# A change to a kernel

A Trainium2 kernel in Tile. Each change is traced through the code before it is run; then its result is given, and at the end why.

## The inputs

From the reference program:

~~~python
D_MODEL = 1024
BATCH = 1
SEQ = 512
DEPTH = 1
CHUNK = 64
N_MEM = 256
EPS = 1e-6
NEG_INF = -1e30
N_NORMS = 6
BRANCH_DIM = D_MODEL // 2
N_BRANCH = 3
HEAD_DIM = 64
A_Q_HEADS = BRANCH_DIM // HEAD_DIM
A_KV_HEADS = 2
A_GROUP = A_Q_HEADS // A_KV_HEADS
A_Q_DIM = A_Q_HEADS * HEAD_DIM
A_KV_DIM = A_KV_HEADS * HEAD_DIM
WINDOW = 128
WINDOW_CHUNKS = WINDOW // CHUNK
ATT_BLOCK = 128
SGU_CHUNK = 128
SGU_GROUPS = 4
SGU_DIM = BRANCH_DIM
SGU_GROUP_DIM = SGU_DIM // SGU_GROUPS
POOL_WINDOWS = (2, 4, 8, 16)
POOL_GROUPS = 4
POOL_DIM = BRANCH_DIM
POOL_GROUP_DIM = POOL_DIM // POOL_GROUPS
IN_SIZES = (A_Q_DIM, A_KV_DIM, A_KV_DIM, SGU_DIM, SGU_DIM, POOL_DIM, N_BRANCH * D_MODEL)
IN_DIM = A_Q_DIM + 2 * A_KV_DIM + 2 * SGU_DIM + POOL_DIM + N_BRANCH * D_MODEL
MEM_HEADS = 4
MEM_HEAD_DIM = 128
MEM_DIM = MEM_HEADS * MEM_HEAD_DIM
D_FF = 4 * D_MODEL
kernel_name = "hybrid_gated_parallel_streaming_trunk"
_drawn_inputs = setup_inputs
def setup_inputs(seed: int = 0) -> dict:
    key = jax.random.key(seed)
    ks = jax.random.split(key, 20)
    f32 = jnp.float32
    def dense(k, shape, fan_in):
        return jax.random.normal(k, shape, f32) * (fan_in ** -0.5)
    return {
        "x": jax.random.normal(ks[0], (BATCH, SEQ, D_MODEL), f32),
        "mem": jax.random.normal(ks[1], (BATCH, N_MEM, D_MODEL), f32),
        "g_norm": 1.0 + 0.1 * jax.random.normal(ks[2], (DEPTH, N_NORMS, D_MODEL), f32),
        "g_mem": 1.0 + 0.1 * jax.random.normal(ks[3], (DEPTH, D_MODEL), f32),
        "w_in": dense(ks[4], (DEPTH, D_MODEL, IN_DIM), D_MODEL),
        "attn_sinks": 0.5 * jax.random.normal(ks[5], (DEPTH, A_Q_HEADS), f32),
        "w_spatial": dense(ks[6], (DEPTH, SGU_GROUPS, SGU_CHUNK, SGU_CHUNK), SGU_CHUNK),
        "b_spatial": 1.0 + 0.1 * jax.random.normal(ks[7], (DEPTH, SGU_GROUPS, SGU_CHUNK), f32),
        "g_sgu": 1.0 + 0.1 * jax.random.normal(ks[8], (DEPTH, SGU_DIM), f32),
        "w_pool": dense(ks[9], (DEPTH, POOL_GROUPS, POOL_GROUP_DIM, POOL_GROUP_DIM), POOL_GROUP_DIM),
        "pool_scale": 1.0 + 0.1 * jax.random.normal(ks[10], (DEPTH, POOL_DIM), f32),
        "w_branch": dense(ks[11], (DEPTH, N_BRANCH, BRANCH_DIM, D_MODEL), BRANCH_DIM),
        "w_out": dense(ks[12], (DEPTH, D_MODEL, D_MODEL), D_MODEL),
        "w_q_mem": dense(ks[13], (DEPTH, D_MODEL, MEM_DIM), D_MODEL),
        "w_kv_mem": dense(ks[14], (DEPTH, D_MODEL, 2 * MEM_DIM), D_MODEL),
        "w_o_mem": dense(ks[15], (DEPTH, MEM_DIM, D_MODEL), MEM_DIM),
        "w_up": dense(ks[16], (DEPTH, D_MODEL, D_FF), D_MODEL),
        "w_down": dense(ks[17], (DEPTH, D_FF, D_MODEL), D_FF),
    }
def setup_inputs(seed=0):
    import zlib
    import numpy as np
    out = dict(_drawn_inputs(seed))
    spreads = {}
    factors = {'attn_sinks': 23.983}
    for name, (base, spread) in spreads.items():
        noise = np.random.default_rng([zlib.crc32(name.encode()), seed]).standard_normal(out[name].shape)
        drawn = base * np.exp(spread * noise) if base else spread * noise
        out[name] = __import__('jax').numpy.asarray(drawn.astype(out[name].dtype))
    for name, factor in factors.items():
        out[name] = (out[name] * factor).astype(out[name].dtype)
    return out
~~~

## The kernel

This version passes the check below. Parts that the changes do not touch are left out, as marked.

~~~python
import math
from contextlib import ExitStack
import numpy as np
import concourse.bass as bass
import concourse.tile as tile
from concourse import mybir
from concourse._compat import with_exitstack
F32 = mybir.dt.float32
F32R = mybir.dt.float32r
AF = mybir.ActivationFunctionType
ALU = mybir.AluOpType
AX = mybir.AxisListType
P = 128
D = 1024
S = 512
NT = S // P
KD = D // P
HALF = 256
M = 256
EPS = 1e-6
NEG = -8e30
NSLOT, NHALF, NBIG = 27, 9, 8
NRING = 6
WARM = 10
NKVQ = 6
LAG = 2
FILL0 = 2
AHEAD = 4
UPK, UP0 = 4, 5
NPAIR = (2, 4, 4, 4)
FIRST = (0, 4, 12, 20, 28)
T_SV = 0
T_SU = T_SV + 4
T_PC = T_SU + 4
T_GATE = T_PC + 4
T_BR = T_GATE + 24
T_OUT = T_BR + 12
T_QM = T_OUT + 8
T_KM = T_QM + 4
T_VM = T_KM + 4
T_OM = T_VM + 4
T_UP = T_OM + 4
T_DN = T_UP + 32
N_W = T_DN + 32
C_ID, C_MA, C_M0, C_RC = 0, 128, 384, 640
C_N = 672
V_G, V_GM, V_PS = 0, 48, 56
V_N = 60
@with_exitstack
def trunk(ctx: ExitStack, tc: tile.TileContext, wkvq, xT, xt0, memT, wst, cst, vec, rows, wsp, wpl, out):
    nc = tc.nc
    tn = ctx.enter_context(tc.tile_pool(name="tn", bufs=1))
    per = ctx.enter_context(tc.tile_pool(name="per", bufs=1))
    wp = ctx.enter_context(tc.tile_pool(name="wp", bufs=1))
    sl = ctx.enter_context(tc.tile_pool(name="sl", bufs=1))
    p1 = ctx.enter_context(tc.tile_pool(name="p1", bufs=1, space=bass.MemoryType.PSUM))
    cp = ctx.enter_context(ExitStack())
    pp = cp.enter_context(tc.tile_pool(name="pp", bufs=7, space=bass.MemoryType.PSUM))
    cs = per.tile([P, C_N], F32, name="cs")
    vc = per.tile([P, 64], F32, name="vc")[:, :V_N]
    ident = cs[:, C_ID:C_ID + P]
    ones = tn.tile([P, 1], F32, name="ones")
    tn.tile([P, 112], F32, name="fill")
    mhalf = tn.tile([P, 4], F32, name="mhalf")
    def slot(name, dt=F32, shape=None):
        return sl.tile(shape or [P, S], dt, name=name, tag="slot", bufs=NSLOT)
    late, extra = [], []
    def half(name):
        return late[1].tile([P, HALF], F32, name=name, tag="half", bufs=NHALF)
    def tiny(name, bufs=3):
        return tn.tile([P, 4], F32, name=name, tag=name, bufs=bufs)
    def pair(name, shape=None):
        return slot(name + "h", F32R, shape), slot(name + "l", F32R, shape)
    def pair_of(pool, name):
        return tuple(pool.tile([P, S], F32R, name=name + z, tag="act", bufs=2 * KD) for z in "hl")
    nbank = [0]
    def bank(name="ps"):
        nbank[0] += 1
        return (pp if nbank[0] % 8 else p1).tile([P, 512], F32, name=name, tag="ps" if nbank[0] % 8 else "t0")
    keep = tc.keep_in_program_order
    def mm(*args, **kw):
        keep(nc.tensor.matmul(*args, **kw))
    def turn(o, i):
        keep(nc.tensor.transpose(o, i, ident))
    wdma = {}
    nparts = [0]
    def parts_of(name, shape=None, at=0):
        nparts[0] += 1
        more = nparts[0] % (NRING + len(extra))
        pool, n = (extra[more], 1) if more < len(extra) else (wp, NRING)
        got = [pool.tile([P, 1024 + P], F32R, name=f"w{c}{name}", tag=f"w{c}", bufs=n) for c in ("hi", "lo")]
        if at is None:
            return got
        got = [z[:, at:at + 1024] for z in got]
        return tuple(z.rearrange("p (a b) -> p a b", a=shape[1]) if shape else z for z in got)
    nraw = [0]
    def wraw(i):
        nraw[0] += 1
        pool = late[0] if len(extra) > 1 and nraw[0] % 2 else wp
        return pool.tile([P, 1024], F32, name=f"wraw{i}", tag="wraw", bufs=2)
    def wtile(i, fence=(), at=0):
        raw, (hi, lo) = wraw(i), parts_of(i, None, at)
        wdma[i] = nc.sync.dma_start(raw, wst[i]).ins
        with ExitStack() as c:
            for ins in fence:
                c.enter_context(tc.issue_after(ins))
            split(hi, lo, raw)
        return hi, lo
    def after(i, dst, src):
        with tc.issue_after(wdma[i]):
            nc.sync.dma_start(dst, src)
    def free(ins):
        return ins
    def split(hi, lo, src, order=free):
        return (order(nc.scalar.copy(hi, src)).ins,
                order(nc.vector.tensor_tensor(lo, src, hi.bitcast(F32), op=ALU.subtract)).ins)
    def split_scaled(hi, lo, src, g, order=free):
        order(nc.scalar.activation(hi, src, AF.Identity, scale=g))
        order(nc.vector.scalar_tensor_tensor(lo, src, g, hi.bitcast(F32), op0=ALU.mult, op1=ALU.subtract))
    def mm3(o, a, b, first, last):
        mm(o, lhsT=a[0], rhs=b[0], start=first, stop=False)
        mm(o, lhsT=a[0], rhs=b[1], start=False, stop=False)
        mm(o, lhsT=a[1], rhs=b[0], start=False, stop=last)
    def blk(w, j, n=P):
        return tuple(z[:, j * n:(j + 1) * n] for z in w)
    def cut(act, lo, hi):
        return tuple(z[:, lo:hi] for z in act)
    def halfcut(hf):
        return hf * HALF, (hf + 1) * HALF
    def gemm(w, act, j0, nk, ps, lo=0, hi=S):
        for k in range(nk):
            mm3(ps, blk(w, j0 + k), cut(act[k], lo, hi), k == 0, k == nk - 1)
    def sqacc(sacc, src, first, n, eng=None, order=free):
        if first:
            order(nc.scalar.activation(sacc, src, AF.Square))
        else:
            sq = half("sq") if n == HALF else slot("sq")
            order(nc.scalar.activation(sq, src, AF.Square))
            order((eng or nc.vector).tensor_tensor(sacc, sacc, sq, op=ALU.add))
    class Rstd:
        def __init__(self, sacc, n, dim=D):
            self.t = n // P
            ps = bank()
            for i in range(self.t):
                mm(ps[:, i:i + 1], lhsT=sacc[:, i * P:(i + 1) * P], rhs=ones, start=True, stop=True)
            ms, self.rs = tiny("ms"), tiny("rs", 4)
            nc.vector.tensor_scalar(ms[:, :self.t], ps[:, :self.t], 1.0 / dim, EPS, op0=ALU.mult, op1=ALU.add)
            nc.gpsimd.tensor_tensor(self.rs[:, :self.t], ms[:, :self.t], mhalf[:, :self.t], op=ALU.pow)
        def spread(self):
            ps = bank()
            for i in range(self.t):
                mm(ps[:, i * P:(i + 1) * P], lhsT=self.rs[:, i:i + 1].broadcast_to([P, P]), rhs=ident,
                   start=True, stop=True)
            return ps[:, :self.t * P]
        def copied(self):
            n = self.t * P
            t = half("rb") if n == HALF else slot("rb")
            self.end = nc.vector.tensor_copy(t, self.spread()).ins
            return t
    with ExitStack() as c1:
        a = c1.enter_context(tc.tile_pool(name="a", bufs=1))
        def whole(name, dt=F32, shape=None):
            return a.tile(shape or [P, 4, HALF], dt, name=name, tag="s", bufs=8)
        rows2 = [a.tile([P, 2, S], F32, name=f"xr{i}", tag="wq", bufs=4) for i in range(4)]
        prob = {0: whole("s0")}
        warm, ps = slot("warm"), bank()
# ... lines 167 to 173 left out
        sink = tn.tile([P, 8], F32, name="sink")
        raw = [(a.tile([P, 4 * S], F32, name=f"rawk{k}", tag="y", bufs=4) if 1 < k < 6 else wraw(f"k{k}"), *parts_of(f"k{k}"))
# ... lines 176 to 186 left out
        for k in range(KD):
            split_scaled(*xg[k], x0[k], vc[:, V_G + k:V_G + k + 1], keep)
            for lo, hi in pieces if not k else [(0, NKVQ * P)]:
                r, h, l = (z[:, lo:hi] for z in raw[k])
                split(h, l, r, keep)
            if k:
                sqacc(sacc, x0[k - 1], k == 1, S, order=keep)
        sqacc(sacc, x0[KD - 1], False, S, order=keep)
        def block(i, w=None, fence=()):
            ps = bank()
            gemm(w or wtile(i, fence), xg, 0, KD, ps)
            return ps
        def scaled(ps, name):
            t = slot(name)
            nc.vector.tensor_tensor(t, ps, rb0, op=ALU.mult)
            return t
# ... lines 203 to 211 left out
        def slot1(name, dt=F32, shape=None):
            return a.tile(shape or [P, S], dt, name=name, tag="slot1", bufs=4)
        kk = slot1("kh", F32R), slot1("kl", F32R)
        split(*kk, scaled(pk, "ks"))
        vh, vl = (slot1(z, F32R, [P, NT, P]) for z in ("vh", "vl"))
        q = []
        for b in range(4):
            q.append(pair(f"q{b}"))
            qend = split(*q[b], scaled(pq[b], f"qs{b}"))
        vs = scaled(pv, "vs")
        def quad(name, dt=F32R):
            return a.tile([P, 4, S], dt, name=name, tag="y", bufs=4)
        yah, yal = quad("yah"), quad("yal")
        nsink = tn.tile([P, 8], F32, name="nsink")
# ... lines 226 to 230 left out
        def products(n):
            ks = max(n - 1, 0) * P
            ps = {(h, bp): bank() for bp in range(2) for h in range(2)}
            for b in range(4):
                for x, y, z in ((0, 0, 0), (0, 1, 1), (1, 0, 2)):
                    for h in range(2):
                        r = slice(h * 64, (h + 1) * 64)
                        mm(ps[h, b // 2][:, b % 2 * 256:(b % 2 + 1) * 256], lhsT=q[b][x][r, n * P:(n + 1) * P],
                           rhs=kk[y][r, ks:ks + 256], start=z == 0, stop=z == 2)
            for h in range(2):
                raws[2 * n + h] = [ps[h, bp] for bp in range(2)]
# ... lines 242 to 260 left out
        def normalised(i):
            es, den, rd = stats[i]
            with tc.high_priority():
                nc.vector.tensor_tensor(den, den, es, op=ALU.add)
                nc.vector.reciprocal(rd, den)
                if i >= len(units) - 2:
                    nc.vector.tensor_tensor(prob[i], prob[i], rd.unsqueeze(2).broadcast_to([P, 4, HALF]), op=ALU.mult)
                    return
            for b in range(4):
                z = prob[i][:, b, :]
                nc.scalar.activation(z, z, AF.Identity, scale=rd[:, b:b + 1])
        def turned(i):
            n, h = units[i]
            ptr[i] = tuple(whole(f"t{i}{z}", F32R, [P, 2, S]) for z in "hl")
            for kb in range(2 if n else 1):
                pt = bank()
                for b in range(4):
                    turn(pt[:, b * P:(b + 1) * P], prob[i][:, b, kb * P:(kb + 1) * P])
                with tc.high_priority():
                    ends[i] = split(*(z[:, kb, :] for z in ptr[i]), pt)
        def mixed(i):
            n, h = units[i]
            r = slice(h * 64, (h + 1) * 64)
            ks = max(n - 1, 0)
            po = bank()
            nb = 2 if n else 1
            for kb in range(nb):
                mm3(po, (vh[:, ks + kb, :], vl[:, ks + kb, :]), tuple(z[:, kb, :] for z in ptr[i]), kb == 0, kb == nb - 1)
            po4 = po[r].rearrange("p (b i) -> p b i", b=4)
            split(yah[r, :, n * P:(n + 1) * P], yal[r, :, n * P:(n + 1) * P], po4)
        def fence(j):
            i = j - FILL0 - AHEAD
            if i >= 0:
                return exps[min(i, len(exps) - 1)], maxed[min(i, len(exps) - 1)]
            return qend if j > 1 else ()
        ssv = tn.tile([P, NT], F32, name="ssv")
        vn, wsv = [], []
        def vgate(t):
            if not wsv:
                wsv.extend(wtile(T_SV + i, fence(8 + i)) for i in range(4))
            ps = bank()
            for k in range(KD):
                mm3(ps, cut(xg[k], t * P, (t + 1) * P), blk(wsv[k // 2], k % 2, 512), k == 0, k == KD - 1)
            vn.append(ps)
        def vgelu(t):
            gv = slot1(f"gv{t}")
            nc.scalar.activation(gv, vn[t], AF.Gelu_apprx_tanh, scale=r0.rs[:, t:t + 1])
            nc.scalar.activation(slot("sq"), gv, AF.Square, accum_out=ssv[:, t:t + 1])
            vn[t] = gv
        c, u = quad("c", F32), quad("u", F32)
        def into(z, g, i, j):
            nc.vector.tensor_tensor(z[:, g, :], block(i, None, fence(j)), rb0, op=ALU.mult)
# ... lines 313 to 327 left out
        for i in range(len(units) + LAG):
            if i == 0:
                for _ in range(FILL0):
                    fill.pop(0)()
            if i < len(units):
                if i % 2 == 0:
# ... lines 334 to 337 left out
            if i >= LAG:
                turned(i - LAG)
            fill.pop(0)()
            if i == 0:
                pt = bank()
                for n in range(NT):
                    turn(pt[:, n * P:(n + 1) * P], vs[:, n * P:(n + 1) * P])
                split(vh, vl, pt.rearrange("p (n c) -> p n c", n=NT))
            if i >= LAG:
                mixed(i - LAG)
# ... lines 348 to 367 left out
        def sub(o, p, q):
            nc.vector.tensor_tensor(o, p, q, op=ALU.subtract)
        def add(o, p, q):
            nc.vector.tensor_tensor(o, p, q, op=ALU.add)
        def mul(o, p, q):
            nc.vector.tensor_tensor(o, p, q, op=ALU.mult)
        def each(y):
            return [tuple(z[:, b, :] for z in y) for b in range(4)]
        ys = {0: each((yah, yal))}
        ncr = tn.tile([P, NT], F32, name="nrs")
        nc.vector.tensor_scalar_mul(ncr, r0.rs, -1.0)
        xs = {i: tuple(whole(f"x{i}{z}", F32R) for z in "hl") for i in (5, 7, 6, 3)}
        def quarters(j):
            lo, hi = rows2[j], rows2[2 + j]
            with tc.issue_after(exps[-1]):
                for i in range(2):
                    for r, k in ((lo, 2 * j + i), (hi, 4 + 2 * j + i)):
                        nc.scalar.activation(r[:, i, :], r[:, i, :], AF.Identity, scale=vc[:, V_G + k:V_G + k + 1])
            a0, a1, b0, b1 = lo[:, :, :HALF], lo[:, :, HALF:], hi[:, :, :HALF], hi[:, :, HALF:]
            def cast(i, src, sign=None):
                h, l = (z[:, 2 * j:2 * j + 2, :] for z in xs[i])
                if sign:
                    split_scaled(h, l, src, sign)
                else:
                    split(h, l, src)
            sub(b1, b1, a1)
            cast(5, b1)
            sub(a1, a0, a1)
            cast(7, a1)
            add(a0, a0, b1)
            cast(6, a0, -1.0)
            sub(b0, a0, b0)
            cast(3, b0)
        def block_of(i, j, tb):
            t = slice(tb * P, (tb + 1) * P)
            if i in xs:
                return tuple(z[:, j, t] for z in xs[i])
            hf, k = {1: (0, j), 2: (0, 4 + j), 4: (1, 4 + j)}[i]
            return tuple(z[:, hf * HALF + tb * P:hf * HALF + (tb + 1) * P] for z in xg[k])
        wq, sg, acc, pss = {}, {}, {}, {}
        def quarter(n, ab, of="wq"):
            got = []
            for pp in range(2):
                t = (a.tile([P, 1024], F32, name=f"wq{ab}", tag="wq", bufs=4) if of == "wq" else wraw(f"q{ab}"))
                nc.sync.dma_start(t, wst[T_GATE + 8 * n + 2 * ab + pp])
                got.append(t)
            return got
        def gathered(n):
            wq[0], wq[1] = quarter(n, 0), quarter(n, 1)
        def plus(q, n, ab):
            for pp in range(2):
                nc.gpsimd.dma_start(q[pp], wst[T_GATE + 8 * n + 2 * ab + pp], accum_op=ALU.add)
        def gready(n, i):
# ... lines 421 to 439 left out
            for pp in range(2):
                w = parts_of(f"g{i}")
                split(*w, src[pp])
                ws.append(w)
            if i == 5:
# ... lines 445 to 449 left out
        GROUP = {1: "y", 6: "y", 7: "y", 4: "y", 5: "z", 3: "z", 2: "x"}
        AT = {1: (0, 0), 2: (0, 0), 6: (0, 1), 3: (0, 1), 7: (1, 1), 4: (1, 0)}
# ... lines 452 to 481 left out
        def bunit(n, cc, t, ws):
            ps = bank()
            for b in range(4):
                mm3(ps, cut(ys[n][b], t * P, (t + 1) * P), cut(ws[b // 2], b % 2 * 512, b % 2 * 512 + 512), b == 0, b == 3)
            if n == 0:
                acc[t, cc] = slot(f"acc{t}{cc}")
                nc.scalar.copy(acc[t, cc], ps)
            else:
                z = sg[t, cc]
                mul(z, z, ps)
                add(acc[t, cc], acc[t, cc], z)
        def bready(n, cc):
            return [wtile(T_BR + 4 * n + 2 * cc + p) for p in range(2)]
        def spatial():
            yb = quad("ybh"), quad("ybl")
            ys[1] = each(yb)
            for g in range(4):
                ps = bank()
                for n in range(NT):
                    mm(ps[:, n * P:(n + 1) * P], lhsT=vn[n][:, g * P:(g + 1) * P], rhs=wsT[:, g, :], start=True, stop=True)
                t = slot(f"sp{g}")
                nc.vector.tensor_tensor(t.rearrange("p (n i) -> p n i", n=NT), ps.rearrange("p (n i) -> p n i", n=NT),
                                        bsp[:, g:g + 1, :].broadcast_to([P, NT, P]), op=ALU.add)
                mul(t, t, u[:, g, :])
                split(*ys[1][g], t)
        def pooled():
            ps = [bank() for _ in range(4)]
            for g in range(4):
                mm(ps[g], lhsT=wpool[:, g, :], rhs=c[:, g, :], start=True, stop=True)
            yc = quad("ych"), quad("ycl")
            ys[2] = each(yc)
            for g in range(4):
                split_scaled(*ys[2][g], ps[g], vc[:, V_PS + g:V_PS + g + 1])
# ... lines 515 to 531 left out
        G = [1, 5, 2, 6, 7, 4, 3]
        steps = [("B", 0, 0), ("B", 0, 1), ("S",), ("P",)] + [("G", 0, i) for i in G] + [("G", 1, i) for i in G] + [
            ("B", 1, 0), ("B", 1, 1)] + [("G", 2, i) for i in G] + [("E", 0), ("E", 1)]
        got = {}
        def prepare(st):
            if st == ("B", 0, 1):
                quarters(0)
                for t in range(NT):
                    nc.vector.scalar_tensor_tensor(vn[t], vn[t], rsv[:, t:t + 1], gsg, op0=ALU.mult, op1=ALU.mult)
            if st == ("S",):
                quarters(1)
                gathered(0)
            if st[0] == "B":
                return bready(*st[1:])
            if st[0] == "G":
                return gready(*st[1:])
            if st[0] == "E":
                return bready(2, st[1])
        for n in range(-2, len(steps)):
            if n + 2 < len(steps):
                got[n + 2] = prepare(steps[n + 2])
            if n < 0:
                continue
            st = steps[n]
            if st[0] == "B":
                for t in range(NT):
# ... lines 558 to 562 left out
            if st[0] == "G":
                gproduct(*st[1:], got[n])
        e = got[len(steps) - 2], got[len(steps) - 1]
        for t, cc in ((0, 0), (0, 1), (1, 0), (1, 1), (2, 0), (3, 0), (2, 1), (3, 1)):
            bunit(2, cc, t, e[cc])
            if (t, cc) == (2, 0):
                merged(0)
    late.append(ctx.enter_context(tc.tile_pool(name="late", bufs=1)))
    x, xend = {}, {}
    def gvec(i, k):
        return vc[:, V_G + i * KD + k:V_G + i * KD + k + 1]
    def rstd(ss, name):
        ms, rs = tiny("ms")[:, 0:1], tiny(name, NT)[:, 0:1]
        nc.vector.scalar_tensor_tensor(ms, ss[:, 0:1], EPS, ss[:, 1:2], op0=ALU.add, op1=ALU.add)
        nc.gpsimd.tensor_tensor(rs, ms, mhalf[:, 0:1], op=ALU.pow)
        return rs
    def squares(ss, c, src):
        nc.scalar.activation(slot("sq"), src, AF.Square, scale=1.0 / 32, accum_out=ss[:, c:c + 1])
    def residual(t, ss, yg):
        rs = rstd(ss, "ry")
        for c in range(2):
            xend[t] = nc.vector.scalar_tensor_tensor(x[t][c], yg[c], rs, x[t][c], op0=ALU.mult, op1=ALU.add).ins
    def factor(t):
        ss = tiny("sx")
        for c in range(2):
            squares(ss, c, x[t][c])
        return rstd(ss, "rx")
# ... lines 590 to 603 left out
    with ExitStack() as c2:
        m = c2.enter_context(tc.tile_pool(name="m", bufs=1))
        late.append(m)
        def big(name, dt=F32, shape=None):
            return m.tile(shape or [P, 4, HALF], dt, name=name, tag="big", bufs=NBIG)
# ... lines 609 to 612 left out
        def fetched(k):
            mt[k] = half(f"mt{k}")
            nc.gpsimd.dma_start(mt[k], memT[k * P:(k + 1) * P, :])
        def memory(k):
            if k + 4 < KD:
                fetched(k + 4)
            split_scaled(*mx[k], mt[k], vc[:, V_GM + k:V_GM + k + 1])
            sqacc(ssm, mt[k], k == 0, M, nc.gpsimd)
        for k in range(4):
            fetched(k)
        def grow(name, at):
            g = big(name, F32, [P, 1024])
            nc.gpsimd.dma_start(g, rows[0:1, at:at + 1024].broadcast_to([P, 1024]))
            return g
# ... lines 627 to 629 left out
        def projected(c, t):
            ps = bank()
            for k in range(KD):
                mm3(ps, cut(mg[k], t * P, (t + 1) * P), blk(wout[c, k // 2], k % 2, 512), k == 0, k == KD - 1)
            if c == 0:
                sss[t] = tiny("sy", NT)
            squares(sss[t], c, ps)
            ygs[t, c] = slot("yg") if c else yg0[t // 2][:, t % 2, :]
            mul(ygs[t, c], ps, g1[:, c * 512:(c + 1) * 512])
            if c:
                residual(t, sss[t], (ygs[t, 0], ygs[t, 1]))
        xm = [pair_of(m, f"xm{k}") for k in range(KD)]
        for c in range(2):
            for p in range(4):
                wout[c, p] = wtile(T_OUT + 4 * c + p)
            if not c:
                extra.append(late[0])
# ... lines 647 to 666 left out
        def keys(h):
            ps = bank()
            gemm(wtile(T_KM + h, (), 16), mx, 0, KD, ps[:, :M], 0, M)
            t = half("kt")
            nc.vector.tensor_tensor(t, ps[:, :M], rbm, op=ALU.mult)
            kend.append(split(*(z[:, h % 2, :] for z in km[h // 2]), t))
        by_channel(0, xm, 2)
        for h in range(4):
# ... lines 675 to 679 left out
        rsc = [tn.tile([P, NT], F32, name=f"rsc{i}") for i in range(2)]
# ... lines 681 to 684 left out
        def act(name, shape=None, dt=F32R):
            return m.tile(shape or [P, S], dt, name=name, tag="act", bufs=2 * KD)
        def queries(*hs):
            w, ps = [wtile(T_QM + h) for h in hs], [bank() for h in hs]
            for k in range(KD):
                for z, p in zip(w, ps):
                    mm3(p, blk(z, k), xm[k], k == 0, k == KD - 1)
            for h, p in zip(hs, ps):
                qm[h] = pair(f"qm{h}")
                qend[h] = split(*qm[h], p)
        def mscores(h):
            sx[h] = [bank() for _ in range(2)]
# ... lines 697 to 710 left out
        def values(t):
            if not wvm:
                wvm.extend(wtile(T_VM + i, ()) for i in range(4))
            ps = bank()
            for k in range(KD):
                mm3(ps, cut(mx[k], t * P, (t + 1) * P), blk(wvm[k // 2], k % 2, 512), k == 0, k == KD - 1)
            vm[t] = pair(f"vm{t}")
            split_scaled(*vm[t], ps, rm.rs[:, t:t + 1])
        def mturned(h):
            for kb in range(2):
                pt = bank()
                for t in range(NT):
                    turn(pt[:, t * P:(t + 1) * P], sx[h][t // 2][:, t % 2, kb * P:(kb + 1) * P])
                ptm[h, kb] = (act(f"p{h}{kb}h"), act(f"p{h}{kb}l")) if h < 2 else pair(f"p{h}{kb}")
                split(*ptm[h, kb], pt)
        def mmixed(h):
            po = bank()
            for kb in range(2):
                mm3(po, cut(vm[kb], h * P, (h + 1) * P), ptm[h, kb], kb == 0, kb == 1)
            om[h] = act(f"om{h}h"), act(f"om{h}l")
            oend[h] = split(*om[h], po)
        values(0)
        for h in range(3):
# ... lines 734 to 736 left out
        queries(3)
        wom = {i: wtile(T_OM + i, qend[1 + i // 2]) for i in (0, 2)}
        mscores(2)
        mturned(0)
# ... lines 741 to 747 left out
        g3 = grow("g3", 3080)
        xf = [pair(f"xf{k}") for k in range(KD)]
        wom.update({i: wtile(T_OM + i, oend[0]) for i in (1, 3)})
        pso = {}
        def attention(t, p):
            if p == 0:
                pso[t] = [bank() for _ in range(2)]
            for c in range(2):
                for h in range(2 * p, 2 * p + 2):
                    mm3(pso[t][c], cut(om[h], t * P, (t + 1) * P), blk(wom[2 * c + p], h % 2, 512), h == 0, h == 3)
            if p == 0:
                return
            ss, yg = tiny("sy", NT), big(f"yo{t}", F32, [P, 2, S])
            for c in range(2):
                squares(ss, c, pso[t][c])
                mul(yg[:, c, :], pso[t][c], g3[:, c * 512:(c + 1) * 512])
            residual(t, ss, (yg[:, 0, :], yg[:, 1, :]))
        attention(0, 0)
        mmixed(2)
        mmixed(3)
        attention(1, 0)
        attention(0, 1)
        attention(1, 1)
        attention(2, 0)
        attention(2, 1)
        by_channel(0, xf, 4)
        attention(3, 0)
        attention(3, 1)
    with ExitStack() as c3:
        f = c3.enter_context(tc.tile_pool(name="f", bufs=1))
        dr = c3.enter_context(tc.tile_pool(name="dr", bufs=1, space=bass.MemoryType.DRAM))
        rel = {}
        def sub(o, p, q):
            nc.vector.tensor_tensor(o, p, q, op=ALU.subtract)
        def add(o, p, q):
            nc.vector.tensor_tensor(o, p, q, op=ALU.add)
        def block_of(i):
            r = i // 2
            if r not in rel:
                rel[r] = f.tile([P, 2, S], F32, name=f"r{r}", tag="r", bufs=5)
            return rel[r]
        def relu2(ps, i, lo, hi):
            z = block_of(i)[:, i % 2, lo:hi]
            nc.scalar.activation(z, ps[:, :hi - lo], AF.Relu)
            nc.scalar.activation(z, z, AF.Square)
        def whole(name):
            return f.tile([P, 1024], F32, name=name, tag="q", bufs=4)
        qs = {}
        def tiles_of(g, ab):
            n = NPAIR[g] // 2
            at = T_DN + FIRST[g] + (2 * ab[0] + ab[1]) * n
            return range(at, at + n)
        def loads(g, *quarters):
            for ab in quarters:
                qs[g, ab] = []
                for pp, i in enumerate(tiles_of(g, ab)):
                    q = wraw(f"q{ab}") if ab[0] else whole(f"q{ab[0]}{ab[1]}")
                    qs[g, ab].append(q)
                    wdma[i] = nc.sync.dma_start(q, wst[i]).ins
                    if ab == (0, 1):
                        nc.gpsimd.dma_start(q, wst[tiles_of(g, (1, 1))[pp]], accum_op=ALU.add)
        wup = [wtile(T_UP + i, oend[2 + i // 2] if i < 4 else (), 16) for i in range(UP0)]
        pss = [bank() for _ in range(UPK)]
        for k in range(KD):
            for j in range(UPK):
                mm3(pss[j][:, :HALF], blk(wup[j], k), cut(xf[k], 0, HALF), k == 0, k == KD - 1)
        for i in range(UPK):
            relu2(pss[i], i, 0, HALF)
        by_channel(1, xf, 4)
        for j in range(UPK, UP0):
            ps = bank()
            gemm(wup[j], xf, 0, KD, ps[:, :HALF], 0, HALF)
            relu2(ps, j, 0, HALF)
        loads(0, (0, 0), (0, 1))
        pools = {"t0": p1}
        def held(name):
            return pools.get(name, pools.get("")).tile([P, 512], F32, name=name, tag=name)
        for j in range(UP0):
            ps = held("t0") if j == UP0 - 1 else bank()
            gemm(wup[j], xf, 0, KD, ps[:, :HALF], HALF, S)
            relu2(ps, j, HALF, S)
        cp.close()
        pools[""] = c3.enter_context(tc.tile_pool(name="p3", bufs=1, space=bass.MemoryType.PSUM))
        extra.append(f)
        xd = dr.tile([S, D], F32, name="xd")
        for t in range(NT):
            for c in range(2):
                nc.sync.dma_start(xd[t * P:(t + 1) * P, c * 512:(c + 1) * 512], x[t][c])
        rq, rq32 = (tn.tile([P, NT], F32, name=z) for z in ("rq", "rq32"))
        for t in range(NT):
            rx = factor(t)
            nc.vector.tensor_tensor(rq[:, t:t + 1], rx, rx, op=ALU.mult)
        nc.vector.tensor_scalar_mul(rq32, rq, 1.0 / 32)
        def up(i, w):
            ps = held("t0")
            gemm(w, xf, 0, KD, ps)
            relu2(ps, i, 0, S)
        xs = {5: [cut(xf[j], HALF, S) for j in range(4)]}
        def quarters():
            def joined(hf, c, t):
                for j in range(4):
                    h, l = cut(xf[4 * c + j], *halfcut(hf))
                    add(t[:, j, :], h.bitcast(F32), l.bitcast(F32))
                return t
            def room(name, tag, bufs):
                return f.tile([P, 4, HALF], F32, name=name, tag=tag, bufs=bufs)
            def new(i):
                h, l = (f.tile([P, 4, HALF], F32R, name=f"xs{i}{z}", tag="xs", bufs=6) for z in "hl")
                xs[i] = [(h[:, j, :], l[:, j, :]) for j in range(4)]
                return h, l
            def seventh(src):
                h, l = new(7)
                z = slot("xs7", F32R)
                xs[7][0] = z[:, :HALF], z[:, HALF:]
                split(*xs[7][0], src[:, 0, :])
                split(h[:, 1:, :], l[:, 1:, :], src[:, 1:, :])
            f.tile([P, 112], F32, name="shift", tag="shift", bufs=1)
            a21, a22 = joined(1, 0, room("x21", "s", 2)), joined(1, 1, room("x22", "q", 4))
            sub(a22, a22, a21)
            a11 = joined(0, 0, room("x11", "q", 4))
            sub(a21, a11, a21)
            seventh(a21)
            add(a11, a11, a22)
            split_scaled(*new(6), a11, -1.0)
            for j in range(4):
                for part in cut(xf[4 + j], *halfcut(0)):
                    sub(a11[:, j, :], a11[:, j, :], part.bitcast(F32))
            split(*new(3), a11)
            def last():
                for j in range(4):
                    split(*xs[5][j], a22[:, j, :])
            return last
        def two_ready(i):
            w0, w1 = (wraw(T_UP + i + j) for j in range(2))
            for j, w in enumerate((w0, w1)):
                nc.sync.dma_start(w, wst[T_UP + i + j])
            r, l = slice(0, 512), slice(512, 1024)
            got = {}
            def cast(p, src, part, at):
                got[p] = cut(part, at, at + 512)
                split(*got[p], src)
            part = [z[:, :1056].rearrange("p (a b) -> p a b", a=2)[:, :, :512] for z in parts_of("u1", None, None)]
            split(*part, w0.rearrange("p (a b) -> p a b", a=2))
            got[2], got[1] = (tuple(z[:, n, :] for z in part) for n in range(2))
            add(w0[:, l], w0[:, l], w1[:, l])
            part = parts_of("u5", None, None)
            cast(5, w0[:, l], part, 16)
            add(w1[:, l], w1[:, l], w1[:, r])
            add(w0[:, l], w0[:, l], w1[:, r])
            cast(6, w0[:, l], part, 640)
            part = parts_of("u7")
            split(*part, w1)
            got[3], got[7] = cut(part, 0, 512), cut(part, 512, 1024)
            add(w0[:, r], w0[:, l], w0[:, r])
            cast(4, w0[:, r], parts_of("u4", None, None), 16)
            return got
        def two(i, ws):
            z = block_of(i)
            c11, c12, c21, c22 = (z[:, c, h * HALF:(h + 1) * HALF] for h in range(2) for c in range(2))
            xa = {1: [cut(xf[k], 0, HALF) for k in range(4)], 2: [cut(xf[4 + k], 0, HALF) for k in range(4)],
                  4: [cut(xf[4 + k], HALF, S) for k in range(4)], **xs}
            y, x2, z5 = (held(n)[:, :HALF] for n in (("v0", "t1")[i // 2 % 2], "t0", "v1"))
            def one(p, ps):
                first = p in (1, 2, 5)
                for k in range(4):
                    w1, a1 = blk(ws[p], k), xa[p][k]
                    for n, (q1, q2) in enumerate(((0, 0), (0, 1), (1, 0))):
                        mm(ps, lhsT=w1[q1], rhs=a1[q2], start=first and k == 0 and n == 0, stop=k == 3 and n == 2,
                           skip_group_check=not first)
            one(1, y)
            nc.scalar.copy(c11, y)
            one(5, z5)
            nc.scalar.copy(c22, z5)
            one(2, x2)
            add(c11, c11, x2)
            nc.scalar.activation(c11, c11, AF.Relu)
            nc.scalar.activation(c11, c11, AF.Square)
            one(6, y)
            nc.scalar.copy(c12, y)
            one(3, z5)
            add(c12, c12, z5)
            def seventh():
                one(7, y)
                add(c22, c22, y)
                nc.scalar.activation(z[:, 1, :], z[:, 1, :], AF.Relu, scale=-1.0)
                nc.scalar.activation(z[:, 1, :], z[:, 1, :], AF.Square)
            def fourth():
                one(4, y)
                nc.scalar.activation(c21, y, AF.Relu)
                nc.scalar.activation(c21, c21, AF.Square)
            return seventh, fourth
        acc, sums = {}, {}
        def halves(g, a):
            at = FIRST[g] + a * NPAIR[g]
            return tuple([rel[(at + j) // 2][:, :, h * HALF:(h + 1) * HALF] for j in range(0, NPAIR[g], 2)] for h in range(2))
        def parts(g, src, name):
            act = parts_of(f"a{name}", [P, 4, HALF])
            for j, z in enumerate(src):
                hi, lo = (z[:, 2 * j:2 * j + 2, :] for z in act)
                if name == 6:
                    split_scaled(hi, lo, z, -1.0)
                else:
                    split(hi, lo, z)
            return act
        def ready(g, i):
            def new(name):
                t = f.tile([P, 4, HALF], F32, name=name, tag="s", bufs=2)
                sums[g, name] = [t[:, j:j + 2, :] for j in range(0, NPAIR[g], 2)]
                return sums[g, name]
            def each(op, *of):
                for z in zip(*of):
                    op(*z)
            def plus(ab, of):
                for q, i in zip(qs[g, ab], tiles_of(g, of)):
                    nc.gpsimd.dma_start(q, wst[i], accum_op=ALU.add)
            a0, a1 = halves(g, 0)
            if i == 1:
                first, second = a0, (0, 0)
# ... lines 966 to 979 left out
            if i == 2:
                first, second = b0, (1, 0)
            if i in (2, 3):
                loads(g, second)
            act, ws = parts(g, first, i), []
            if i == 5:
                each(add, first, first, a0)
                each(sub, new("s3"), a0, a1)
            for q in qs[g, second]:
                w = parts_of(f"b{i}")
                split(*w, q)
                ws.append(w)
            if i in (1, 5, 6):
                plus((0, 0), {1: (0, 1), 5: (1, 1), 6: (1, 0)}[i])
            return act, ws
        BANKS = {1: "y", 7: "y", 6: "y", 4: "y", 5: "z", 3: "z", 2: "y"}
        ADDED = {1: ((0, 0, 1),), 6: ((0, 1, -1),), 7: ((1, 1, -1),), 4: ((1, 0, 1),),
                 5: ((1, 1, -1),), 3: ((0, 1, -1),), 2: ((0, 0, 1),)}
        banks = {}
        def product(g, i, act, ws, between=None):
            for tb in range(2):
                name = BANKS[i] + str(tb)
                new = i in (1, 5, 2)
                if new:
                    banks[name] = held(name)
                ps = banks[name]
                for j in range(NPAIR[g]):
                    if between and tb and not j:
                        between[0]()
                    w1, w2 = tuple(z[:, j, tb * P:(tb + 1) * P] for z in act), cut(ws[j // 2], j % 2 * 512, j % 2 * 512 + 512)
                    for n, (q1, q2) in enumerate(((0, 0), (0, 1), (1, 0))):
                        mm(ps, lhsT=w1[q1], rhs=w2[q2], start=new and j == 0 and n == 0,
                           stop=j == NPAIR[g] - 1 and n == 2, skip_group_check=not new)
                for hf, c, sign in ADDED[i]:
                    if (hf, c, tb) not in acc:
                        acc[hf, c, tb] = slot(f"c{hf}{c}{tb}")
                        nc.scalar.activation(acc[hf, c, tb], ps, AF.Identity, scale=float(sign))
                    else:
                        (add if sign > 0 else sub)(acc[hf, c, tb], acc[hf, c, tb], ps)
            if between:
                between[1]()
        xt, gy, eh = {}, [], []
        def down(act, ws):
            finish = None
            for t in range(NT):
                hf, tb = divmod(t, 2)
                got, last = [], t == NT - 1
                order = keep if t >= NT - 2 else free
                for lo, hi in ((0, 512), (512, 896), (896, 1024)) if last else ((0, 512), (512, 1024)):
                    n, c = hi - lo, lo // 512
                    ps = held(("v0", "v1", "y0", "y1", "z0", "z1", "t0", "t1", "v0")[2 * t + len(got)])[:, :n]
                    for j in range(4):
                        mm3(ps, cut(act[j], t * P, (t + 1) * P), cut(ws[j], lo, hi), j == 0, j == 3)
                    yv = acc[hf, c, tb][:, lo - 512 * c:hi - 512 * c]
                    if hi == D:
                        gain(t, got[0], order)
                    order(nc.vector.tensor_tensor(yv, yv, ps, op=ALU.add))
                    s2 = tiny("s2")[:, 0:1]
                    nc.scalar.activation(slot("sq")[:, :n], yv, AF.Square, scale=rq32[:, t:t + 1], accum_out=s2)
                    got.append((lo, hi, yv, slot("yg")[:, :n], s2))
                    if finish and lo == 0:
                        finish()
                finish = ended(t, got, order)
            finish()
        def gain(t, part, order):
            lo, hi, yv, yg, _ = part
            c = lo // 512
            order(nc.vector.scalar_tensor_tensor(yg, yv, rq[:, t:t + 1], gy[c][:, lo - 512 * c:hi - 512 * c],
                                                 op0=ALU.mult, op1=ALU.mult))
        def ended(t, got, order):
            rs, ms = tiny("rst", 2)[:, 0:1], tiny("m2")[:, 0:1]
            order(nc.vector.scalar_tensor_tensor(ms, got[0][4], EPS, got[1][4], op0=ALU.add, op1=ALU.add))
            gain(t, got[1], order)
            if len(got) > 2:
                m2, ms = ms, tiny("m2")[:, 0:1]
                order(nc.vector.tensor_tensor(ms, got[2][4], m2, op=ALU.add))
            nc.gpsimd.tensor_tensor(rs, ms, mhalf[:, 0:1], op=ALU.pow)
            if len(got) > 2:
                gain(t, got[2], order)
            def finish():
                for lo, hi, yv, yg, _ in got:
                    order(nc.vector.scalar_tensor_tensor(yv, yg, rs, xt[t][:, lo:hi], op0=ALU.mult, op1=ALU.add))
                    if hi % 512 == 0:
                        hf, tb = divmod(t, 2)
                        nc.sync.dma_start(out[t * P:(t + 1) * P, hi - 512:hi], acc[hf, hi // 512 - 1, tb])
            return finish
        steps = [("M", 0, 1), ("U", 5), ("M", 0, 5), ("V", 6), ("M", 0, 6), ("M", 0, 7), ("M", 0, 3)]
        for g in range(1, 4):
            u = FIRST[g] + 4
            steps += [("V", u), ("M", g - 1, 4), ("M", g - 1, 2), ("V", u + 2), ("M", g, 1), ("V", u + 4), ("M", g, 5), ("V", u + 6),
                      ("M", g, 6), ("M", g, 7), ("M", g, 3)]
        steps += [("M", 3, 4), ("M", 3, 2)]
        steps += [("D",)]
        def prepare(st):
            if st[0] == "U":
                return wtile(T_UP + st[1])
            if st[0] == "V":
                return two_ready(st[1])
            if st[0] == "D":
                gy.extend(slot(f"gy{c}") for c in range(2))
                for c in range(2):
                    nc.sync.dma_start(gy[c], rows[0:1, 1032 + c * 512:1032 + (c + 1) * 512].broadcast_to([P, 512]))
                ws = [wtile(T_DN + FIRST[4] + j) for j in range(4)]
                for t in range(NT):
                    xt[t] = whole(f"xt{t}")
                    nc.sync.dma_start(xt[t], xd[t * P:(t + 1) * P, :])
                return ws
            if st[0] == "M":
                g, i = st[1:]
                got = ready(g, i)
                if i == 4 and g < 3:
                    loads(g + 1, (0, 0), (0, 1))
                return got
        got, rest = {}, None
        for n in range(2):
            got[n] = prepare(steps[n])
        fifth = quarters()
        for n, st in enumerate(steps):
            if st[0] == "U":
                up(st[1], got.pop(n))
                if all(z[0] != "U" for z in steps[n + 1:]):
                    fifth()
            elif st[0] == "V":
                rest = two(st[1], got.pop(n))
            elif st[0] == "M":
                product(st[1], st[2], *got.pop(n), rest)
                if rest and steps[n - 1][1] >= FIRST[4]:
                    for j in range(2):
                        i = steps[n - 1][1] + j
                        eh.append(pair(f"e{i}"))
                        split(*eh[-1], rel[i // 2][:, j, :])
                rest = None
            else:
                down(eh, got.pop(n))
            if n + 2 < len(steps):
                got[n + 2] = prepare(steps[n + 2])
def _stationary(w, cols):
    k = w.shape[0] // P
    return [np.ascontiguousarray(w[:, c].reshape(k, P, P).transpose(1, 0, 2)).reshape(P, k * P) for c in cols]
def _stream(w_in, w_branch, w_out, w_q_mem, w_kv_mem, w_o_mem, w_up, w_down):
    r = np.arange
    blocks = lambda o, n: [r(o + i * P, o + (i + 1) * P) for i in range(n)]
    heads = [np.concatenate([r(b * 64, b * 64 + 64), r((4 + b) * 64, (4 + b) * 64 + 64)]) for b in range(4)]
    moving = lambda w: [np.ascontiguousarray(w[2 * i * P:2 * (i + 1) * P].reshape(2, P, 512).transpose(1, 0, 2))
                        .reshape(P, 1024) for i in range(4)]
    two = lambda w, k, c: np.concatenate([w[(k + j) * P:(k + j + 1) * P, c * 512:(c + 1) * 512] for j in range(2)], axis=1)
    t = moving(w_in[:, 1280:1792])
    t += _stationary(w_in, blocks(768, 4))
    t += _stationary(w_in, blocks(1792, 4))
    for n in range(3):
        w = w_in[:, 2304 + n * D:2304 + (n + 1) * D]
        t += [two(w, 4 * a + 2 * p, c) for a in range(2) for c in range(2) for p in range(2)]
    for n in range(3):
        wb = w_branch[n]
        if n == 0:
            wb = wb[np.concatenate(heads)]
        t += [two(wb, 2 * p, c) for c in range(2) for p in range(2)]
    t += [two(w_out, 2 * p, c) for c in range(2) for p in range(4)]
    t += _stationary(w_q_mem, blocks(0, 4))
    t += _stationary(w_kv_mem, blocks(0, 4))
    t += moving(w_kv_mem[:, 512:])
    t += [two(w_o_mem, 2 * p, c) for c in range(2) for p in range(2)]
    t += _stationary(w_up, blocks(0, 6))
    t += _stationary(np.roll(w_up, D // 2, 0), blocks(6 * P, 26))
    t += [two(w_down, FIRST[g] + NPAIR[g] * a + 2 * p, c) for g in range(4) for a in range(2) for c in range(2)
          for p in range(NPAIR[g] // 2)]
    t += [w_down[i * P:(i + 1) * P] for i in range(FIRST[4], 32)]
    return np.stack(t)
def _first(w_in):
    r = np.arange
    heads = [np.concatenate([r(b * 64, b * 64 + 64), r((4 + b) * 64, (4 + b) * 64 + 64)]) for b in range(4)]
    return np.ascontiguousarray(w_in[:, np.concatenate([r(512, 768)] + heads)]).reshape(KD, P, NKVQ * P)
def _constants():
    c = np.zeros((P, C_N), np.float32)
    c[:, C_ID:C_ID + P] = np.eye(P)
    q = np.arange(P)[:, None] // 64
    k = np.arange(256)[None, :] // 64
    c[:, C_MA:C_MA + 256] = np.where((k <= q + 2) & (k >= q), 0.0, NEG)
    c[:, C_M0:C_M0 + 256] = np.where(k <= q, 0.0, NEG)
    c[:, C_RC:C_RC + 16] = 1.0 / (np.arange(16) + 1.0)
    return c
def kernel(**inputs):
    import concourse.bacc as bacc
    from concourse.bass_utils import run_bass_kernel_spmd
    v = {k: np.asarray(a) for k, a in inputs.items()}
    cols = lambda a: a.reshape(-1, P).T
    w = {k: v[k][0] for k in ("w_in", "w_branch", "w_out", "w_q_mem", "w_kv_mem", "w_o_mem", "w_up", "w_down")}
    arrays = {
        "wkvq": _first(w["w_in"]),
        "xT": np.ascontiguousarray(v["x"][0].T),
        "xt0": np.ascontiguousarray(v["x"][0]),
        "memT": np.ascontiguousarray(v["mem"][0].T),
        "wst": _stream(**w),
        "cst": _constants(),
        "vec": np.ascontiguousarray(np.concatenate(
            [cols(v["g_norm"][0]), cols(v["g_mem"][0]), cols(v["pool_scale"][0])], axis=1)),
        "rows": np.concatenate([v["attn_sinks"][0], v["b_spatial"][0].reshape(-1), v["g_sgu"][0],
                                v["g_norm"][0, 5], v["g_norm"][0, 1], v["g_norm"][0, 3]])[None, :],
        "wsp": np.ascontiguousarray(v["w_spatial"][0].transpose(2, 0, 1)),
        "wpl": np.ascontiguousarray(v["w_pool"][0].transpose(1, 0, 2)),
    }
    nc = bacc.Bacc("TRN2", target_bir_lowering=False, num_devices=1, dynamic_dma_scratch_size=8192)
    args = [nc.dram_tensor(k, a.shape, mybir.dt.from_np(a.dtype), kind="ExternalInput").ap()
            for k, a in arrays.items()]
    args.append(nc.dram_tensor("out", (S, D), F32, kind="ExternalOutput").ap())
    with tile.TileContext(nc) as tc:
        trunk(tc, *args)
    r = run_bass_kernel_spmd(nc, [arrays], core_ids=[0])
    return r.results[0]["out"][None]
~~~

## The check

Each version is built for the chip and then run in the instruction-level simulator with its race detector on. The run must end, and the outputs must be finite and agree with the reference within bounds. A version can fail by a data race, a semaphore race, a deadlock, NaN or inf, wrong values, a read of memory that it has not written, or a refusal by the build. The simulator fills memory that was never written with NaN and refuses most reads of bytes that still belong to an earlier tile. Tile gives a tile its slot at its first write; tiles of one tag take their slots in the order in which the code first writes them, while other ready work may be reordered; a deadlock over slots is found when the kernel is built. The race detector takes semaphore waits and drains, with what follows from them, as order. Queue order serves between TensorE's matmuls and transposes, except in the row-tile case below; on another engine it does not order a compute instruction's write after an earlier compute instruction's read, whatever the distance. It also counts as data races, when nothing orders them, two engines on one PSUM bank and 32-partition quadrant, reads included; two matmuls from different row tiles of one tiling mode into one bank and quadrant; and two Pool instructions in which different Q7 cores both read or both write the same 16 partitions, the cores being counted from each operand's start partition. A wait on an engine's compute instruction covers its earlier compute instructions. Most reads of SBUF or PSUM bytes last written under another tensor's name are refused, padding included.

## Change 1, to the kernel above

~~~diff
--- before.py
+++ after.py
@@ -26,7 +26,7 @@
 LAG = 2
 FILL0 = 2
 AHEAD = 4
-UPK, UP0 = 4, 5
+UPK, UP0 = 4, 4
 NPAIR = (2, 4, 4, 4)
 FIRST = (0, 4, 12, 20, 28)
 T_SV = 0
@@ -838,10 +838,6 @@
             rx = factor(t)
             nc.vector.tensor_tensor(rq[:, t:t + 1], rx, rx, op=ALU.mult)
         nc.vector.tensor_scalar_mul(rq32, rq, 1.0 / 32)
-        def up(i, w):
-            ps = held("t0")
-            gemm(w, xf, 0, KD, ps)
-            relu2(ps, i, 0, S)
         xs = {5: [cut(xf[j], HALF, S) for j in range(4)]}
         def quarters():
             def joined(hf, c, t):
@@ -864,6 +860,8 @@
             f.tile([P, 112], F32, name="shift", tag="shift", bufs=1)
             a21, a22 = joined(1, 0, room("x21", "s", 2)), joined(1, 1, room("x22", "q", 4))
             sub(a22, a22, a21)
+            for j in range(4):
+                split(*xs[5][j], a22[:, j, :])
             a11 = joined(0, 0, room("x11", "q", 4))
             sub(a21, a11, a21)
             seventh(a21)
@@ -873,10 +871,6 @@
                 for part in cut(xf[4 + j], *halfcut(0)):
                     sub(a11[:, j, :], a11[:, j, :], part.bitcast(F32))
             split(*new(3), a11)
-            def last():
-                for j in range(4):
-                    split(*xs[5][j], a22[:, j, :])
-            return last
         def two_ready(i):
             w0, w1 = (wraw(T_UP + i + j) for j in range(2))
             for j, w in enumerate((w0, w1)):
@@ -1063,7 +1057,7 @@
                         hf, tb = divmod(t, 2)
                         nc.sync.dma_start(out[t * P:(t + 1) * P, hi - 512:hi], acc[hf, hi // 512 - 1, tb])
             return finish
-        steps = [("M", 0, 1), ("U", 5), ("M", 0, 5), ("V", 6), ("M", 0, 6), ("M", 0, 7), ("M", 0, 3)]
+        steps = [("M", 0, 1), ("M", 0, 5), ("V", 4), ("M", 0, 6), ("V", 6), ("M", 0, 7), ("M", 0, 3)]
         for g in range(1, 4):
             u = FIRST[g] + 4
             steps += [("V", u), ("M", g - 1, 4), ("M", g - 1, 2), ("V", u + 2), ("M", g, 1), ("V", u + 4), ("M", g, 5), ("V", u + 6),
@@ -1071,8 +1065,6 @@
         steps += [("M", 3, 4), ("M", 3, 2)]
         steps += [("D",)]
         def prepare(st):
-            if st[0] == "U":
-                return wtile(T_UP + st[1])
             if st[0] == "V":
                 return two_ready(st[1])
             if st[0] == "D":
@@ -1091,15 +1083,11 @@
                     loads(g + 1, (0, 0), (0, 1))
                 return got
         got, rest = {}, None
-        for n in range(2):
-            got[n] = prepare(steps[n])
-        fifth = quarters()
+        got[0] = prepare(steps[0])
+        quarters()
+        got[1] = prepare(steps[1])
         for n, st in enumerate(steps):
-            if st[0] == "U":
-                up(st[1], got.pop(n))
-                if all(z[0] != "U" for z in steps[n + 1:]):
-                    fifth()
-            elif st[0] == "V":
+            if st[0] == "V":
                 rest = two(st[1], got.pop(n))
             elif st[0] == "M":
                 product(st[1], st[2], *got.pop(n), rest)
@@ -1139,8 +1127,8 @@
     t += _stationary(w_kv_mem, blocks(0, 4))
     t += moving(w_kv_mem[:, 512:])
     t += [two(w_o_mem, 2 * p, c) for c in range(2) for p in range(2)]
-    t += _stationary(w_up, blocks(0, 6))
-    t += _stationary(np.roll(w_up, D // 2, 0), blocks(6 * P, 26))
+    t += _stationary(w_up, blocks(0, 4))
+    t += _stationary(np.roll(w_up, D // 2, 0), blocks(4 * P, 28))
     t += [two(w_down, FIRST[g] + NPAIR[g] * a + 2 * p, c) for g in range(4) for a in range(2) for c in range(2)
           for p in range(NPAIR[g] // 2)]
     t += [w_down[i * P:(i + 1) * P] for i in range(FIRST[4], 32)]
~~~

### Trace

1. Hunks in order.
 - `UPK, UP0 = 4, 4`: the `wup` list has four tiles; `for j in range(UPK, UP0)` is empty; the `held("t0")` choice moves to j = 3.
 - `up` is removed, and with it one use of bank `t0` per call.
 - In `quarters`, the splits of `a22` into `xs[5]` (upper halves of `xf[0..3]`, tag "slot") move ahead of `a11`; `last` is gone.
 - `steps`: U5 disappears, V4 is added, and V6 moves between M(0,6) and M(0,7).
 - `prepare` loses its "U" arm.
 - Start-up: M(0,1) is prepared, then `quarters()` runs, then M(0,5) is prepared.
 - Main loop: the "U" branch is gone.
 - `_stream`: 4 plain `w_up` blocks, then 28 rolled ones.

2. Weight layout. Does index `T_UP + i` still name block i? 4 + 28 = 32 tiles, so `T_DN` stays. `blocks(4 * P, 28)` starts at column 512, which is block 4. Rolling rows by 512 puts rows 512..1023 in k = 0..3. `wup` reads tiles 0..3, unrolled, against `xf[k]` in order. `two_ready(4)` reads tiles 4 and 5, both rolled, as `two_ready(6)` reads 6 and 7. The host and kernel boundaries agree.

3. Coverage of the up blocks. `relu2` writes blocks 0..3 in both halves: `rel[0]`, `rel[1]`. V4 writes `rel[2]`, V6 `rel[3]`, then for g = 1 V8, V10, V12, V14; g = 2 V16..V22; g = 3 V24..V30. Every pair 4..31 occurs once. Group 0 (`NPAIR` 2, `FIRST` 0) needs blocks 0..3 only, all before `prepare(steps[0])`.

4. Is each `rel` complete before it is read? M(1,1) is prepared after step M(0,2), and V4 and V6 are long finished in code order: V4's `seventh` and `fourth` are issued in M(0,6), V6's in M(0,7). M(1,5) is prepared after M(1,1), whose product issued V10's tail, so `a1` = `rel[4]`, `rel[5]` exists. Complete.

5. Does every V have an M behind it to issue `rest`? V4→M(0,6), V6→M(0,7), V8→M(0,4), V10→M(1,1), and the loop pattern afterwards likewise. The last, V30→M(3,6), also builds `e30` and `e31`. No `rest` is overwritten before use. The `eh` test reads `steps[n - 1][1] >= FIRST[4]` only where `rest` is set, so `steps[n-1]` is a V.

6. The moved split. It overwrites `xf[0..3][:, 256:512]`. Who still needs the old contents?
 - The `wup` second-half gemms, `cut(act[k], 256, 512)`, are coded before `quarters`; Tile places the write behind these TensorE reads.
 - `joined(1, 0, ...)` reads them for `a21`, earlier in code than the split.
 - `joined(0, 0, ...)` reads `halfcut(0)`, lower columns.
 - The `part` loop reads `xf[4 + j]`, lower columns.
 - In `two`, `xa[1]` uses `xf[k]` columns 0..255, and `xa[2]` and `xa[4]` use `xf[4 + k]`.
 The removed `up(5)` was the only later reader of the originals. The question closes on `sub(a22, a22, a21)`, which precedes the split, and on the absence of any later write to `a22`: `add(a11, a11, a22)` only reads it. So `xs[5]` receives the same value as the old `last` gave.

7. Operands of V4. `xs[5]`, `xs[7]`, `xs[6]` and `xs[3]` are all set in `quarters()` before `two(4)` expands `**xs`. The split pieces are written under the `xf` tile's own name and read under it. `xs[7][0]` comes from slot `xs7`, the other three from `h, l`. All are F32R in SBUF, legal for TensorE.

8. PSUM. `two(4)` takes `("v0", "t1")[0]` = v0, `two(6)` t1, `two(8)` v0; `t0` and `v1` serve each. The products hold y0, y1 and z0, z1 as running sums. The p3 tags are y0, y1, z0, z1, v0, v1, t1: seven banks, plus `t0` in p1 = 8. Does inserting V4 inside group 0 clear a running sum? `first_mm` clears bits over its own bank only (the Trainium skill, page "PSUM — Partial Sum Buffer"). V4's starts fall in v0, v1 and t0, so y and z keep their bits. In V4 `one(6, y)` follows `one(1, y)` in v0 with `start=False`, and `one(3, z5)` follows `one(5, z5)`, as the sum needs.

9. The handover of banks at `cp.close()`. The last old-style block, j = 3, takes `held("t0")` from p1 at line `ps = held("t0") if j == UP0 - 1`. The others use `bank()`. `pools` has only "t0" before p3 opens, and the only name requested then is "t0". No missing pool.

10. Ring of split weights. After `extra.append(f)` the period is 6 + 2 = 8. A group-0 M takes 2 calls (`parts` and one `q`), a later M 3, a V 4. Start: M(0,1) 1-2, M(0,5) 3-4, V4 5-8, M(0,6) 9-10, V6 11-14. When V6 is prepared, after step M(0,5), the live ones are... corrected in step 11.

11. Correction: V6 is step 4, so it is prepared after step 2 (V4). V4's u7 and u4 parts (calls 7, 8) are then still awaited by `seventh` and `fourth`. V6's calls 11-14 reuse the places of 3-6, which belong to M(0,5) and to V4's u1 and u5, whose matmuls are already issued. M(0,7) then uses 15-16, over 7-8, prepared after M(0,6) issued their readers. The middle case V10, M(1,1), V12 spans 4 + 3 + 4 = 11 calls: the last one takes u7's place. Its readers in M(1,1)'s product do not use V12, and Tile may issue them first. No cycle appears. The changed phase of `nparts` at the append matters only if an old part is still awaited by later code; the four `wup` parts have all their matmuls issued by then.

12. Raw tiles. `two_ready` takes two consecutive `wraw` calls, one from each pool, and all uses lie in the same function. The quarters with `ab[0]` set are loaded in `ready` and split there. No raw tile is held waiting on a later one, apart from `w0` on the `w1` of the same `two_ready`.

13. Tags "q", "s", "xs", "r". "q": `loads(0, ...)` takes 2, x22 and x11 the other 2; group 1 asks for 4 when M(0,4) is prepared, after x22 and x11 are dead. "s": x21 ends with `seventh(a21)` before `ready(0, 5)` asks for "s3", the same relative order as before, since M(0,5) is now prepared after `quarters()`. The rest of `ready` is left out. "xs": 3 pairs = 6. "r": rel[0..4] fill 5; rel[5] (V10) needs rel[0], whose group-0 preparations finish with M(0,5).

14. Slots. 16 for `xf`, 1 for `xs7`, 8 accumulators: 25 of 27, with `sq` in between. The first-write order, squares, `xs7`, accumulators, is not altered. `xs[5]` needs no new slot.

15. Numerics. Blocks 4 and 5 move to the seven-product form already used on 26 blocks. Rounding grows only for these two, with the same high/low three-term products.

16. Forecast. The riskiest new access is the early overwrite of `xf[0..3]`'s upper halves. It is closed by `a21`'s join preceding it, and by the removal of `up`, the last reader. The second risk, ring order with V4 inside group 0, closes by the counts of step 11. No fault followed from any printed line; the left-out lines of `ready` leave some doubt. The version is expected to pass.

Verdict before the run: it passes the check (chance of passing: 85 in 100).

### Result

The version passed the check.

## Why change 1 passed

A near version deadlocked:

~~~text
DeadlockException: Deadlock detected!
Tile q00_5048 (needed by I-5049, InstDMACopy from kernel.py::806) is waiting for a slot of tag 'q' of pool 'f' (bufs=4); all of that tag's slots are held by q00_4412, q01_4414, x11_4624, x22_4610.
Tile wrawq(1, 0)_5129 (needed by I-5130, InstDMACopy from kernel.py::806) is waiting for a slot of tag 'wraw' of pool 'wp' (bufs=2); all of that tag's slots are held by wraw79_4797, wraw80_5000.
Tile x21_4605 (needed by I-4606, InstTensorTensor from kernel.py::783) is waiting for a slot of tag 's' of pool 'f' (bufs=2); all of that tag's slots are held by s1_4590, s3_4597.
[cut]
~~~

From that version to this one:

~~~diff
--- before.py
+++ after.py
@@ -1084,7 +1084,7 @@
                 return got
         got, rest = {}, None
-        for n in range(2):
-            got[n] = prepare(steps[n])
+        got[0] = prepare(steps[0])
         quarters()
+        got[1] = prepare(steps[1])
         for n, st in enumerate(steps):
             if st[0] == "V":
~~~

The place most easily broken is tag "s" of pool `f`, which has two slots. `x21` needs one inside `quarters()`, and `ready(0, 5)` makes long-lived sums. Here `quarters()` runs between `got[0] = prepare(steps[0])` and `got[1] = prepare(steps[1])`, so `x21` is first written before `s3` and has its last read in `seventh(a21)`.

The near version prepared both steps first. Its message says so: `x21_4605` waits for tag 's', whose slots are held by `s1_4590` and `s3_4597`. The ids put `s1` and `s3` just before `x21`. The line `each(sub, new("s3"), a0, a1)` makes `s3` at i == 5. The line that makes `s1` is left out; by its id it is likely in the same call.

The likely cycle: `s3` is kept for M(0,7), whose weight parts follow V6's in the ring. V6's parts reuse places of V4's, and `two(4)` needs the `xs` tiles that come from `x21`. The waits on 'q' (held partly by `x11`, `x22`) and 'wraw' look like consequences.

The deciding rule is the check's: slots of one tag go out in code order of first writes. The bufs=2 comes from the code. The near version is stopped at build, so no program reaches a chip.

The trace in hindsight. The forecast was right. Step 13 decided it: x21 "ends with `seventh(a21)` before `ready(0, 5)` asks for "s3"", which is the order the near version reversed. It named only `s3`; `s1` stands in left-out lines, and step 13 says the rest of `ready` is not printed. Step 10's "after step M(0,5)" is corrected in step 11 (V6 is step 4, prepared after step 2). Step 4 stays false in one label: by `halves`, `a0, a1 = halves(g, 0)` are the two column halves of the same blocks, so for g = 1 `a1` is the upper half of `rel[2]` and `rel[3]`, while `rel[4]` and `rel[5]` are what `halves(1, 1)` returns. Its conclusion, that V10's blocks are complete in code order when M(1,5) is prepared, holds all the same. The ring count of 8 places and 11 calls for V10, M(1,1), V12 recounts correctly. Step 11's "Tile may issue them first" and step 12's "No raw tile is held waiting on a later one" were partly guesses; the pass shows no deadlock from either in this build. Step 16 ranked the `xf` overwrite and the ring above this slot order.

To carry over. When a schedule's start-up is reordered, check for each small tag whether a short-lived tile is first written before the tiles of that tag that stay live until work depending on that short-lived tile has run.
